# A change to a kernel

A Trainium2 kernel in raw Bass. Each change is traced through the code before it is run; then its result is given, and at the end why.

## The inputs

From the reference program:

~~~python
D_MODEL = 1024
BATCH = 1
SEQ = 256
DEPTH = 1
CHUNK = 64
N_MEM = 256
EPS = 1e-6
NEG_INF = -1e30
N_NORMS = 6
BRANCH_DIM = D_MODEL // 2
N_BRANCH = 3
HEAD_DIM = 64
A_Q_HEADS = BRANCH_DIM // HEAD_DIM
A_KV_HEADS = 2
A_GROUP = A_Q_HEADS // A_KV_HEADS
A_Q_DIM = A_Q_HEADS * HEAD_DIM
A_KV_DIM = A_KV_HEADS * HEAD_DIM
WINDOW = 128
WINDOW_CHUNKS = WINDOW // CHUNK
ATT_BLOCK = 128
SGU_CHUNK = 128
SGU_GROUPS = 4
SGU_DIM = BRANCH_DIM
SGU_GROUP_DIM = SGU_DIM // SGU_GROUPS
POOL_WINDOWS = (2, 4, 8, 16)
POOL_GROUPS = 4
POOL_DIM = BRANCH_DIM
POOL_GROUP_DIM = POOL_DIM // POOL_GROUPS
IN_SIZES = (A_Q_DIM, A_KV_DIM, A_KV_DIM, SGU_DIM, SGU_DIM, POOL_DIM, N_BRANCH * D_MODEL)
IN_DIM = A_Q_DIM + 2 * A_KV_DIM + 2 * SGU_DIM + POOL_DIM + N_BRANCH * D_MODEL
MEM_HEADS = 4
MEM_HEAD_DIM = 128
MEM_DIM = MEM_HEADS * MEM_HEAD_DIM
D_FF = 4 * D_MODEL
DEPTH_2 = 2
N_A = DEPTH_2 // 2
N_B = DEPTH_2 - N_A
N_HEADS = D_MODEL // HEAD_DIM
N_META = 16
BLOCK = 128
CONV_WIDTH = 3
def setup_inputs(seed=0):
    out = dict(first_inputs(seed))
    for name, value in second_inputs(seed + 1).items():
        if name != "x":
            out[name + "_2"] = value
    return out
def setup_inputs(seed=0):
    import zlib
    import numpy as np
    out = dict(_drawn_inputs(seed))
    spreads = {}
    factors = {'attn_sinks': 8.0,
     'norm_mix_g_2': 5.196,
     'norm_ffn_g_2': 4.959,
     'ffn_conv_b_2': 8.0,
     'rw_w1_2': 8.0,
     'rw_w2_2': 8.0,
     'rw_a0_2': 4.356,
     'rw_a1_2': 4.645,
     'rw_a2_2': 4.725,
     'rw_lnx_g_2': 64.0,
     'rw_lnx_b_2': 64.0,
     'kv_norm_g_2': 26.658,
     'final_norm_g_2': 8.082}
    for name, (base, spread) in spreads.items():
        noise = np.random.default_rng([zlib.crc32(name.encode()), seed]).standard_normal(out[name].shape)
        drawn = base * np.exp(spread * noise) if base else spread * noise
        out[name] = __import__('jax').numpy.asarray(drawn.astype(out[name].dtype))
    for name, factor in factors.items():
        out[name] = (out[name] * factor).astype(out[name].dtype)
    return out
~~~

## The kernel

This version passes the check below. Parts that the changes do not touch are left out, as marked.

~~~python
from contextlib import ExitStack
from dataclasses import dataclass
import numpy as np
import concourse.bass as bass
from concourse import mybir
ALU = mybir.AluOpType
ACT = mybir.ActivationFunctionType
F32 = mybir.dt.float32
AX_X = mybir.AxisListType.X
P = 128
D = 1024
KT = D // P
S = 256
META = 16
L = S + META
RING = 8
BLK = 8 * P
EPS = 1e-6
GN_EPS = 64e-5
NEG = -1e30
GB = 4
# ... lines 22 to 46 left out
N_COLS = _n
CH = 64
LEVELS = (2, 4, 8, 16, 32)
NC = 5
def shape_constants():
# ... lines 52 to 70 left out
    for m in LEVELS:
        parts[f"level{m}"] = (h // (2 * m) == t // (2 * m)) & (h % (2 * m) >= m) & (t % (2 * m) < m)
    parts["centre"] = (r == c) - (r // CH == c // CH) / CH
# ... lines 74 to 80 stand in the diff
    t = np.arange(16) + 1
    parts["inv_cnt"] = np.tile(np.concatenate([1.0 / np.minimum(t, w) for w in (2, 4, 8, 16)]), (P, 1))
    at, n = {}, 0
    for k, v in parts.items():
        at[k] = (n, n + v.shape[1])
        n += v.shape[1]
    return np.concatenate([np.asarray(v, np.float32) for v in parts.values()], axis=1), at
CONSTS, CONST_AT = shape_constants()
class Chain:
    def __init__(self, eng, sem):
        self.eng, self.sem, self.n, self.loop = eng, sem, 0, None
    def __call__(self, ins):
        ins.then_inc(self.sem, 1)
# ... lines 94 to 100 left out
class Marks:
    def __init__(self, sem, names):
        self.sem, self.names, self.next = sem, names.split(), 0
    def reach(self, ins, name):
        assert self.names[self.next % len(self.names)] == name, (self.names[self.next], name)
        self.next += 1
        ins.then_inc(self.sem, 1)
    def wait(self, eng, name, it=None):
        n = self.names.index(name) + 1
        eng.wait_ge(self.sem, n if it is None else it * len(self.names) + n)
class Steps:
    def __init__(self, sem, steps):
        self.sem, self.at, n = sem, {}, 0
# ... lines 114 to 116 left out
    def wait(self, eng, name, n=1):
        eng.wait_ge(self.sem, self.at[name] + n)
# ... lines 119 to 147 left out
        self.t, self.width, self.at = tensor, width, 0
# ... lines 149 to 160 left out
def program(nc, stream, x_t, mem_t, meta_t, cols_d, consts_d, sinks_d, ws_t, b_sp, w_pool,
            w1_d, a1_d, g1_d, w2_d, a2_d, g2_d, out_t):
    with ExitStack() as ctx:
        def sem(name):
            return ctx.enter_context(nc.semaphore(name))
        ring = ctx.enter_context(nc.sbuf_tensor("ring", [P, RING, BLK], F32))
        consts = ctx.enter_context(nc.sbuf_tensor("consts", [P, CONSTS.shape[1]], F32))
        cols = ctx.enter_context(nc.sbuf_tensor("cols", [P, N_COLS], F32))
        res = ctx.enter_context(nc.sbuf_tensor("res", [P, KT, L], F32))
        small = ctx.enter_context(nc.sbuf_tensor("small", [P, 64], F32))
        rs = ctx.enter_context(nc.sbuf_tensor("rs", [P, L], F32))
        width = (212863 // 4) - (RING * BLK + CONSTS.shape[1] + N_COLS + KT * L + 64 + L) - 16
        width -= width % 8
        arena = ctx.enter_context(nc.sbuf_tensor("arena", [P, width], F32))
        ps = ctx.enter_context(nc.psum_tensor("ps", [P, 8, 512], F32))
        def const(name, rows=P):
            a, b = CONST_AT[name]
            return consts[0:rows, a:b]
        def col(name, k, rows=P):
            return cols[0:rows, COLS[name] + k:COLS[name] + k + 1]
# ... lines 181 to 185 left out
        ident = const("ident")
# ... lines 187 to 222 left out
        tmp_at = one.at
# ... lines 224 to 238 left out
        act_chain, dve_chain, pool_chain = sem("act_chain"), sem("dve_chain"), sem("pool_chain")
# ... lines 240 to 242 left out
        ev = {}
# ... lines 244 to 298 left out
        def product_at(y, i, p, more=1):
            bank, at = y.place[p]
# ... lines 301 to 312 left out
        kkn, r_y = ar[:, 0], ar[:, 1]
        bb, k2 = bk[:, 0], bk[:, 1]
        vv, gg = two.take(KT, L), two.take(KT, L)
        lw_at = two.at
        lw = two.take(KT, L)
        s16a, s16b = two.take(L), two.take(L)
# ... lines 319 to 321 left out
        two.at = 4 * KT * L
        twa, twa_back, tg1_first, tg0 = two.take(L), two.take(L), two.take(L), s16b
        two.at = lora_at
        wa_now, g1s = two.take(KT, P), two.take(KT, 160)
        wa_back = arena[:, tmp_at:tmp_at + KT * P].rearrange("p (k m) -> p k m", k=KT)
        w2s, a2s = two.take(D), two.take(D)
        g2s, g2t = two.take(D), two.take(D)
        assert two.at <= sq_at
        xx = two.take(KT, L)
        xm = [two.take(KT, L) for _ in range(3)]
        tg1 = xm[1][:, 0, :]
        two.at = lora_at
# ... lines 334 to 336 left out
        two.at = lora_at + KT * (64 + 64 + 160) + 4 * D + 4 * KT * L
        en = two.take(KT, L)
        dec = two.take(KT, NC)
        two.at = chunk_at
# ... lines 341 to 347 left out
        two.at = lw_at
# ... lines 349 to 359 left out
        at = KT * L * 3 + 4 * L + F2 * L
# ... lines 361 to 368 left out
        at = KT * L * 7 + 4 * L + F2 * L
# ... lines 370 to 376 left out
        at = three.at
# ... lines 378 to 421 left out
        lora_mm, head_mm = sem("lora_mm"), sem("head_mm")
        pe2 = Marks(sem("time_mix_pe"), "wa heads_turned g1 kk_sum")
        act2m = Marks(sem("time_mix_act"), "tw heads_kept tg tg1 kk_squared tg1_moved kk_root")
        dve2 = Marks(sem("time_mix_dve"), "wa_summed rk kk_floor kk_inv kkn")
        pool2 = Marks(sem("time_mix_pool"), "heads_scaled wa_scaled")
        y1_sq, hn_raw = sem("y1_squared"), sem("hn_raw")
        y_pe = Steps(sem("y_pe"), "centred_a:4 sum_a:1 spread_a0:1 centred_b:1 spread_a1:1 sum_b:1 spread_a2:1 spread_a3:1 spread_b:1")
        y_act = Steps(sem("y_act"), "squared_a:4 root_a:1 squared_b:1 root_b:1")
        y_dve = Steps(sem("y_dve"), "gated_a:4 var_a:1 inv_a:1 gated_b:1 var_b:1 inv_b:1")
        TA, TB = META + CH * (NC - 2), CH
        PART_A, PART_B = slice(0, TA), slice(TA, L)
# ... lines 433 to 442 stand in the diff
            return t0, META if c == 0 else CH
        def levels_of(c):
            return LEVELS[:3] if c == 0 else LEVELS
# ... lines 446 to 465 left out
        def gps(n, w=L):
            return ps[:, n, 0:w]
# ... lines 468 to 472 left out
        def second_tensor(pe, mm, tiles, total):
# ... lines 474 to 481 left out
            def lora_now_and_back(i):
                for k in (2 * i, 2 * i + 1):
                    mm(gps(4), wa_now[:, k, :], res[:, k, :], k == 0, k == KT - 1)
                    last = mm(gps(5), wa_back[:, k, :], res[:, k, :], k == 0, k == KT - 1)
                return last
            pe.wait_ge(ld_l, 16 * 7)
            pool2.wait(pe, "wa_scaled")
# ... lines 489 to 493 left out
            for i in range(1, 4):
                last = lora_now_and_back(i)
# ... lines 496 to 502 stand in the diff
                for n in range(4):
                    b = FIRST["rw_r"] + n
                    if i == 0:
                        arrived(pe, b)
                    for k in (2 * i, 2 * i + 1):
                        last = mm(gps(n), ring[:, b % RING, k * P:(k + 1) * P], xm[0][:, k, :], k == 0, k == KT - 1)
                    if i == 3:
                        last.then_inc(used, 1)
            def lora_in(m0, m1, bank):
# ... lines 512 to 515 left out
            act2m.wait(pe, "heads_kept")
# ... lines 517 to 521 left out
            pe.sem_inc(ev["lora"], GB)
            def beside(n):
                return 4 + n % GB
            def lora_out(j, bank, freed, w, src, w_b=None, src_b=None):
                n = j % 8
                pe.wait_ge(*freed)
                last = mm(gps(bank), w[:, n * P:(n + 1) * P], src, True, w_b is None)
                if w_b is not None:
                    last = mm(gps(bank), w_b[0:32, n * P:(n + 1) * P], src_b, False, True)
                last.then_inc(lora_mm, 1)
            for n in range(4, KT):
                tiles("rw_r", FIRST["rw_r"] + n, 1, xm[0], L, j0=n)
# ... lines 534 to 545 stand in the diff
                tiles("rw_v", FIRST["rw_v"] + n, 1, xm[2], L, j0=n)
                if n == 0:
                    act2m.wait(pe, "tg1_moved")
                lora_out(16 + n, beside(at), freed, g2s, tg0[:, :], g2t, tg1[0:32, :])
            value_block(0, 0, (ev["lora"], GB + 13))
# ... lines 551 to 578 stand in the diff
            for n in range(5, 8):
                value_block(n, 17 + n, (ev["exp_rk"], n))
            pe.wait_ge(ev["rw_v"], GB + 8)
            pe.wait_ge(ev["exp_rk"], 8)
            pe.wait_ge(ev["lora"], GB + 24)
            chunk_tensor(pe, mm)
            def first_outputs(j, part, freed, g0, slices):
# ... lines 586 to 588 left out
                for k in range(KT):
                    if j == 0:
                        pe.wait_ge(gated, g0 + k // slices + 1)
                    last = mm(ps[:, j, part], ring[:, b % RING, k * P:(k + 1) * P], bb[:, k, part],
                              k == 0, k == KT - 1)
                if freed:
                    last.then_inc(used, 1)
            y_dve.wait(pe, "gated_b")
# ... lines 597 to 603 stand in the diff
                first_outputs(j, PART_B, True, 4, 4)
            pe.sem_inc(ev["rw_o"], GB)
            seven_products(pe, mm, "rw_o")
            def total_of(i, bank):
                pe.wait_ge(sq_added, i + 1)
                at = slice(K0 if i >= 2 else 0, L)
                mm(gps(bank, L - at.start), const("mean"), sqb[:, 0, at], True, False)
                pe.wait_ge(res_sq, 8 * i + 8)
                mm(gps(bank, L - at.start), const("mean"), sqb[:, 7, at], False, True).then_inc(summed, 1)
# ... lines 613 to 663 left out
        def seven_products(pe, mm, name, second=None, only=None, within=None):
# ... lines 665 to 669 left out
            for i in y.pairs() if only is None else (only,):
# ... lines 671 to 674 left out
                for g, n in enumerate(y.groups):
# ... lines 676 to 686 left out
                    for p in ORDER:
                        if p in (6, 7, 3):
                            pe.wait_ge(w_summed, done + {6: 2, 7: 3, 3: 4}[p])
                        bank = y.place[p][0]
# ... lines 691 to 720 left out
        def x_sums(link, tt, name, at=slice(None)):
# ... lines 722 to 727 left out
        def seven_vector(dve, tt, name, quads, then=None, ready=1):
# ... lines 729 to 738 left out
        def chunk_tensor(pe, mm):
# ... lines 740 to 755 left out
            def slope(c):
                bank = 2 * (c % 2)
# ... lines 758 to 860 left out
            def centre_a(i):
                if i == 0:
                    pe.wait_ge(o_copied, NC - 1)
# ... lines 864 to 870 stand in the diff
            slope(1)
            grams(1)
            flip(0)
# ... lines 874 to 947 left out
            centre_a(2)
            centre_a(3)
            keys(4)
# ... lines 951 to 958 stand in the diff
            y_dve.wait(pe, "inv_a")
            spread_a(0)
            pe.wait_ge(o_copied, NC)
            mm(ps[:, 0, :], const("centre"), r_y[:, :, PART_B]).then_inc(y_pe.sem, 1)
# ... lines 963 to 970 stand in the diff
        def keep_busy(pe, mm, n):
            for _ in range(n):
                mm(ps[:, 6, L:512], const("ones"), consts[:, 0:512 - L])
        def z_products(pe, mm, u):
# ... lines 975 to 977 left out
            for i in range(3):
                for p in range(2):
                    r = slice(64 * p, 64 * p + 64)
# ... lines 981 to 1028 left out
        def second_scalar(act, link, f, root):
            cp = nc.scalar.copy
            for i in range(4):
# ... lines 1032 to 1034 left out
                for k in (2 * i, 2 * i + 1):
                    last = f(hnp[:, k, 1:L + 1], res[:, k, :], ACT.Copy, scale=col("mix_g", k))
                last.then_inc(hn_raw, 1)
            root(6, L, which=9)
# ... lines 1039 to 1065 stand in the diff
                    f(ep, cum, ACT.Exp).then_inc(decays_up, 1)
                    f(en, cum, ACT.Exp, scale=-1.0).then_inc(decays_up, 1)
                    f(epre, epre, ACT.Exp).then_inc(decays_up, 1)
                act.wait_ge(ev["rw_k"], GB + n + 1)
# ... lines 1070 to 1082 stand in the diff
            for n in range(KT):
                act.wait_ge(head_mm, KT + n + 1)
                cp(hnp[:, n, 0:L], gps(4 + (14 + n) % GB)).then_inc(ev["exp_rk"], 1)
            for n in range(5, 8):
                value_kept(n)
                lora_kept(16 + n, 4 + (17 + n) % GB)
# ... lines 1089 to 1102 left out
        def residual_scalar(act, f, name, gain, seven):
            for j in range(KT):
# ... lines 1105 to 1109 left out
                f(hf[:, j, at], res[:, j, at], ACT.Copy, scale=col(gain[0], gain[1] + j)).then_inc(res_scaled, 1)
        def ffn_scalar(act, f, root, name, layer, which):
# ... lines 1112 to 1116 left out
            for m in range(F2):
                if m % 2:
                    keep_first_product(act, name + "_up", m)
                for s in (2 * m, 2 * m + 1):
                    act.wait_ge(ev[name + "_up"], GB + s + 1)
                    act.wait_ge(ffm, m0 + m + 1)
                    f(cu[:, s % 4, :], uu[:, s % 4, :], ACT.Identity, scale=cols[:, wc + s:wc + s + 1],
                      bias=cols[:, bc + s:bc + s + 1]).then_inc(ffc, 1)
                act.wait_ge(conv_done, layer * 2 * F2 + 2 * m + 1)
                f(cu[:, (2 * m) % 4, :], cu[:, (2 * m) % 4, :], ACT.Silu).then_inc(ffs, 1)
        def chunk_scalar(act):
            f, cp = nc.scalar.activation, nc.scalar.copy
            def turn(c):
                if c < NC - 1:
# ... lines 1131 to 1133 left out
                    for p in range(2):
                        src = ps[:, 6 + p, :].rearrange("p (q j) -> p q j", q=KT)
                        if c:
                            ins = cp(low[c % 2][:, :, p, :], src)
                        else:
                            ins = f(low[0][:, :, p, :], src, ACT.Copy, scale=const("meta_rows")[:, 0:1])
                        ins.then_inc(low_copied, 1)
# ... lines 1141 to 1143 left out
                for p in range(2):
                    s_ = HALF[1 - p]
                    cp(uv[c % 2][s_, :, p, :], ps[s_, 5, :].rearrange("p (q j) -> p q j", q=KT)).then_inc(v_copied, 1)
            def keys(c):
# ... lines 1148 to 1152 left out
                cp(akv[c % 2], ps[:, 6, :].rearrange("p (q j) -> p q j", q=KT)).then_inc(akv_copied, 1)
            def upper(c):
                act.wait_ge(uu_ready, c + 1)
                cp(uv[c % 2][HALF[1], :, 1, :], ps[HALF[1], 4, :].rearrange("p (q j) -> p q j", q=KT)
                   ).then_inc(u_upper, 1)
            def answer(c):
                t0, w = span_of(c)
                act.wait_ge(o_ready, c + 1)
                cp(ar[:, 1, :, t0:t0 + w], ps[:, 5, :].rearrange("p (q j) -> p q j", q=KT)[:, :, 0:w]
                   ).then_inc(o_copied, 1)
            def squared_a(i):
                y_pe.wait(act, "centred_a", i + 1)
                f(y_sq[:, 2 * i:2 * i + 2, PART_A], ps[:, BANK_A[i], 0:2 * TA].rearrange("p (n t) -> p n t", n=2),
# ... lines 1166 to 1172 stand in the diff
                if c == NC - 1:
                    squared_a(0)
                    squared_a(1)
# ... lines 1176 to 1180 left out
                if c == NC - 1:
                    root("a", PART_A)
                answer(c)
            y_pe.wait(act, "centred_b")
            f(y_sq[:, :, PART_B], ps[:, 0, :].rearrange("p (n t) -> p n t", n=KT), ACT.Square).then_inc(y_act.sem, 1)
            root("b", PART_B)
        def stick_scalar(act, f, t):
            if t < KT:
# ... lines 1189 to 1196 left out
                f(e, e, ACT.Ln, bias=one_c).then_inc(k_ln, 1)
# ... lines 1198 to 1200 left out
        def second_vector(dve, link, v, tt, stt, ts, inverse_root, take):
# ... lines 1202 to 1223 left out
            def take_r(j0, j1):
                for j in range(j0, j1):
                    dve.wait_ge(used, FIRST["rw_r"] + j + 1)
                    cpv(r_y[:, j, :], gps(j % GB)).then_inc(ev["rw_r"], 1)
            pe2.wait(dve, "heads_turned")
            mix(5, 2)
            mix(2, 1)
            take_r(0, 4)
# ... lines 1232 to 1238 stand in the diff
            link(ins)
            tt(epre, cum, lw, ALU.subtract).then_inc(decays_summed, 1)
            for n in range(KT):
                dve.wait_ge(used, FIRST["rw_k"] + n + 1)
                cpv(k2[:, n, :], gps(n % GB)).then_inc(ev["rw_k"], 1)
                dve.wait_ge(ev["rw_k"], GB + n + 1)
                ts(kkn[:, n, :], k2[:, n, :], col("k_k", n), None, ALU.mult)
            link(tt(same_head, ident, const("centre"), ALU.subtract))
            ts(same_head, same_head, 64.0, None, ALU.mult)
            dve.wait_ge(ev["lora"], GB + 16)
            link(stt(out=hnp[:, :, 0:L], in0=bb, scalar=-1.0, in1=col_wide("k_a", 0, KT, L), op0=ALU.add,
                     op1=ALU.mult))
            link(stt(out=k2, in0=hnp[:, :, 0:L], scalar=1.0, in1=k2, op0=ALU.add, op1=ALU.mult))
            for n in range(KT):
                last = stt(out=hnp[:, n, 0:L], in0=r_y[:, n, :], scalar=col("r_k", n), in1=k2[:, n, :], op0=ALU.mult,
# ... lines 1254 to 1265 stand in the diff
            dve.wait_ge(decays_up, 3)
            tt(bb, bb, en, ALU.mult)
            tt(k2, k2, en, ALU.mult)
            stt(out=kkn, in0=kkn, scalar=-1.0, in1=epre, op0=ALU.mult, op1=ALU.mult)
# ... lines 1270 to 1272 left out
            for n in range(KT):
                dve.wait_ge(ev["exp_rk"], n + 1)
                dve.wait_ge(ev["rw_v"], GB + n + 1)
                dve.wait_ge(ev["lora"], GB + 16 + n + 1)
                link(tt(rkv[:, n, :], vv[:, n, :], hnp[:, n, 0:L], ALU.mult))
                stt(out=rkv[:, n, :], in0=rkv[:, n, :], scalar=col("lnx_b", n), in1=gg[:, n, :], op0=ALU.add,
                    op1=ALU.mult)
            def gate(name, src, part, ns):
# ... lines 1281 to 1290 stand in the diff
            def gate_a(i):
                y_act.wait(dve, "squared_a", i + 1)
                gate("a", ps[:, BANK_A[i], 0:2 * TA].rearrange("p (n t) -> p n t", n=2), PART_A, slice(2 * i, 2 * i + 2))
            def outputs_a(i):
                y_pe.wait(dve, f"spread_a{i}")
                outputs(ps[:, SPREAD_A[i], 0:2 * TA].rearrange("p (n t) -> p n t", n=2), PART_A, slice(2 * i, 2 * i + 2))
            chunk_vector(dve, link, v, tt, cpv, gate_a, variance, inverse)
            outputs_a(0)
            y_act.wait(dve, "squared_b")
            gate("b", ps[:, 0, :].rearrange("p (n t) -> p n t", n=KT), PART_B, slice(0, KT))
# ... lines 1301 to 1309 left out
            def add_to_res(name, i):
                for j in range(2):
                    dve.wait_ge(used, FIRST[name] + j + 1)
                    at = tokens(name)
                    tt(res[:, j, at], res[:, j, at], gps(j % GB, L - at.start), ALU.add).then_inc(ev[name], 1)
# ... lines 1315 to 1352 left out
            def quads_scaled(name, i, dst):
# ... lines 1354 to 1366 left out
                tt(dst, dst, over(rs[:, at], 2), ALU.mult).then_inc(ev[name], 2)
# ... lines 1368 to 1382 left out
            for j in range(2):
                dve.wait_ge(used, FIRST["sb_k"] + j + 1)
                tt(kT[:, j, :], gps(4 + j), rs[:, 0:L], ALU.mult).then_inc(ev["sb_k"], 1)
# ... lines 1386 to 1405 left out
            for i in range(4):
                part = hf[:, 2 * i:2 * i + 2, META:L]
                tt(part, part, over(rs[:, META - K0:L2], 2), ALU.mult).then_inc(final, 1)
        def ffn_vector(dve, link, tt, stt, name, layer, quads_scaled):
            b = FIRST[name + "_up"]
            width = L - tokens(name).start
# ... lines 1412 to 1415 left out
            for m in range(F2):
# ... lines 1417 to 1420 left out
                else:
                    for s in (2 * m, 2 * m + 1):
                        dve.wait_ge(used, b + s + 1)
                        tt(uu[:, s % 4, :], gps(3 + 4 * (s % 2), width), rs[:, 0:width], ALU.mult).then_inc(ev[up], 1)
                if m >= F2 - 2:
                    weight_sums(dve, tt, down, 0, m - F2 + 2)
                for s in (2 * m, 2 * m + 1):
                    dve.wait_ge(ffc, layer * 2 * F2 + s + 1)
                    for back, tap in ((1, 1), (2, 0)):
                        at = wc + tap * 2 * F2 + s
                        c = cu[:, s % 4, back:width]
                        ins = stt(out=c, in0=uu[:, s % 4, 0:width - back], scalar=cols[:, at:at + 1], in1=c, op0=ALU.mult,
# ... lines 1433 to 1435 left out
                        else:
                            ins.then_inc(conv_done, 1)
# ... lines 1438 to 1443 left out
        def chunk_vector(dve, link, v, tt, cpv, gate_a, variance, inverse):
            def blocks(bank):
                return ps[:, bank, :].rearrange("p (q j) -> p q j", q=KT)
            ident = over(const("ident64"), KT)
            def grams(c):
                for hq in range(2):
                    dve.wait_ge(gram_ready, 2 * c + hq + 1)
                    for p in range(2):
                        tt(gram[c][:, 4 * hq:4 * hq + 4, p, :],
                           ps[:, 4 + 2 * hq + p, :].rearrange("p (q j) -> p q j", q=4),
                           over(const("causal" if c else "causal0"), 4), ALU.mult).then_inc(gram_masked, 1)
            def slope(c):
# ... lines 1456 to 1461 left out
                tt(tm[c % 2], ysb[c % 2], ident, ALU.add).then_inc(t_added[c % 2], 1)
            def flip(c):
                dve.wait_ge(u_ready[c % 2], past(c, 1) + 1)
                tt(tmt[c], blocks(2 * (c % 2)), ident, ALU.add).then_inc(t_added[c % 2], 1)
            def grow_y(c, m):
# ... lines 1467 to 1469 left out
                tt(ysb[c % 2], blocks(2 * (c % 2)), over(const(f"level{m}"), KT), ALU.mult).then_inc(y_masked[c % 2], 1)
# ... lines 1471 to 1563 left out
        def stick_vector(dve, t, tt, stt, ts, cpv):
            b, c, e = t % 2, (t - 1) % 2, ee[t % 3]
            if t < KT:
# ... lines 1567 to 1580 left out
                ts(ll[b], zs[b], 0.0, None, ALU.max).then_inc(k_l1, 1)
# ... lines 1582 to 1597 left out
        def _(sp):
# ... lines 1599 to 1629 left out
        def _(pe):
            def mm(out, lhs, rhs, start=True, stop=True):
                return nc.tensor.matmul(out, lhs, rhs, start=start, stop=stop)
# ... lines 1633 to 1656 left out
            def slice_done(part, whole, which, k):
                if k in (0, 2, 4):
                    pe.wait_ge(part, 3 * which[0] + k // 2 + 1)
# ... lines 1660 to 1679 left out
            mm(ps[:, 4, 0:S], const("mean"), y1[:, 0, :]).then_inc(summed, 1)
# ... lines 1681 to 1772 left out
            mm(ps[:, 0, 0:S], const("mean"), sq[:, 7, :], False, True).then_inc(summed, 1)
# ... lines 1774 to 1776 left out
            for j in range(4):
# ... lines 1778 to 1784 left out
                if j == 1:
# ... lines 1786 to 1788 left out
                    mm(ps[:, 4, 0:S], const("mean"), sq[:, 1, :], False, True).then_inc(summed, 1)
# ... lines 1790 to 1851 left out
            pe.wait_ge(mm_y, 1)
            mem_out(0, 0, 8)
            tail_dve.wait(pe, "mem_done")
# ... lines 1855 to 1860 stand in the diff
            total_ym(1)
            for j in range(2, UH):
                up_half(j, 0)
            for j in range(UH):
                up_half(j, 1)
            def total_hf():
                pe.wait_ge(rooted, 7)
                tail_dve.wait(pe, "hf_added")
                mm(ps[:, 7, 0:S], const("mean"), sq[:, 0, :], True, False)
                mm(ps[:, 7, 0:S], const("mean"), sq[:, 1, :], False, True).then_inc(tail_pe.sem, 1)
# ... lines 1871 to 1893 left out
        def _(act):
            link = Chain(act, act_chain)
            f = nc.scalar.activation
            def root(bank, t, scale=1.0, which=0):
                act.wait_ge(summed, which)
                f(rs[:, 0:t], ps[:, bank, 0:t], ACT.Sqrt, bias=eps_c, scale=scale).then_inc(rooted, 1)
            act.dma_start(merged, x_t).then_inc(ld_x, 16)
            act.dma_start(consts[:, 0:3 * P], consts_d[:, 0:3 * P]).then_inc(ld_c, 16)
# ... lines 1902 to 1906 left out
            act.dma_start(consts[:, 3 * P:], consts_d[:, 3 * P:]).then_inc(ld_rest, 16)
# ... lines 1908 to 1927 left out
            def gate_up(i):
                act.wait_ge(ev["gate"], 2 * (i + 1))
                f(gates[:, 2 * i:2 * i + 2, :].rearrange("p a (b t) -> p (a b) t", b=2), QUADS["gate"][i % 2][:, 4:8, :],
                  ACT.Sigmoid).then_inc(gates_up, 1)
# ... lines 1932 to 1979 left out
            for j in range(KT):
# ... lines 1981 to 1983 left out
                f(y1[:, j, :], y1[:, j, :], ACT.Copy, scale=col("g_norm", 8 + j)).then_inc(tail_act.sem, 1)
# ... lines 1985 to 1990 left out
            for i in range(4):
                tail_dve.wait(act, "res_out", i + 1)
                for k in (2 * i, 2 * i + 1):
                    f(h[:, k, :], xr[:, k, :], ACT.Copy, scale=col("g_norm", 16 + k)).then_inc(tail_act.sem, 1)
# ... lines 1995 to 1998 left out
            for e in range(8):
                act.wait_ge(mm_m, e // 4 + 1)
                ins = f(msc[:, e, :], ps[:, 4 + e // 2, (e % 2) * 256:(e % 2) * 256 + 256], ACT.Exp,
                        bias=small[:, 16 + e:17 + e], scale=128 ** -0.5, accum_out=small[:, 24 + e:25 + e])
                ins.then_inc(mm_p, 1)
# ... lines 2004 to 2016 left out
            def root_ym(hh):
                act.wait_ge(summed, 6 + hh)
                f(rs[:, HALVES[hh]], ps[:, 6 + hh, 0:P], ACT.Sqrt, bias=eps_c).then_inc(rooted, 1)
            def scaled_hf(hh):
                for k in range(KT):
                    tail_dve.wait(act, ("res_ym0", "res_ym1")[hh], k // 4 + 1)
                    f(h[:, k, HALVES[hh]], xr[:, k, HALVES[hh]], ACT.Copy,
                      scale=col("g_norm", 32 + k)).then_inc(tail_act.sem, 1)
# ... lines 2025 to 2055 left out
        def _(dve):
            link = Chain(dve, dve_chain)
            v = nc.vector
            tt, stt, ts = v.tensor_tensor, v.scalar_tensor_tensor, v.tensor_scalar
# ... lines 2060 to 2079 left out
            for i in range(4):
                c = slice(2 * i, 2 * i + 2)
                tt(h[:, c, :], hu[:, c, :], over(rs[:, 0:S], 2), ALU.mult).then_inc(norm_part if i < 3 else normed, 1)
            for j in range(4):
                dve.wait_ge(used, FIRST["in"] + j + 1)
                tt(qkv[:, j, :], ps[:, 4 + j, 0:S], rs[:, 0:S], ALU.mult).then_inc(ev["qfirst"], 1)
# ... lines 2086 to 2112 left out
            tt(memn, memn, over(rs[:, 0:S], KT), ALU.mult).then_inc(normed0, 1)
# ... lines 2114 to 2116 left out
            for r in range(2):
# ... lines 2118 to 2122 left out
                for q in range(8 // per):
                    ins = stt(out=sc[:, per * q:per * q + per, :],
# ... lines 2125 to 2130 left out
                ts(m, m, -1.0, None, ALU.mult).then_inc(at_m, 1)
# ... lines 2132 to 2150 left out
            tt(sv, sv, over(rs[:, 0:S], 4), ALU.mult).then_inc(arms_dve.sem, 1)
# ... lines 2152 to 2166 left out
            for u in range(24):
# ... lines 2168 to 2175 left out
                else:
                    tt(tmp[:, br, :], g, src, ALU.mult).then_inc(ev["branch"], 1)
                    dve.wait_ge(ev["branch"], GB + u + 1)
                    ins = tt(merged[:, n, :], merged[:, n, :], tmp[:, br, :], ALU.add)
                    if u < 23:
                        link(ins)
                    else:
                        ins.then_inc(merged_done, 1)
# ... lines 2184 to 2187 left out
            for j in range(KT):
                dve.wait_ge(used, FIRST["out"] + j + 1)
                v.tensor_copy(y1[:, j, :], ps[:, j % GB, 0:S]).then_inc(ev["out"], 1)
                if j >= 2:
                    tail_act.wait(dve, "out", 2 * j - 1)
                    ins = tt(sq[:, 0, :], sq[:, 0, :], sq[:, j - 1, :], ALU.add)
                    if j < KT - 1:
                        link(ins)
                    else:
                        ins.then_inc(tail_dve.sem, 1)
# ... lines 2198 to 2208 left out
            for j in range(4):
                tail_pe.wait(dve, "queries", j + 1)
                tt(qm[:, j, :], ps[:, j, 0:S], rs[:, 0:S], ALU.mult).then_inc(ev["mem_q"], 1)
            for c in range(2):
# ... lines 2213 to 2217 left out
                ts(m, m, -(128 ** -0.5), None, ALU.mult).then_inc(mm_m, 1)
            for c in range(2):
# ... lines 2220 to 2222 left out
                part = msc[:, 4 * c:4 * c + 4, :]
                tt(part, part, tot.unsqueeze(2).to_broadcast([P, 4, 2 * P]), ALU.mult).then_inc(mm_n, 1)
# ... lines 2225 to 2316 left out
        def _(pool):
# ... lines 2318 to 2320 left out
            for n in (4, 2, 1):
                ins = g.tensor_tensor(y1[:, 0:n, :], y1[:, 0:n, :], y1[:, n:2 * n, :], ALU.add)
                if n > 1:
                    link(ins)
                else:
                    ins.then_inc(mem_added, 1)
# ... lines 2327 to 2333 left out
            inv = const("inv_cnt").rearrange("p (a b) -> p a b", a=4)
            for k in range(4):
# ... lines 2336 to 2338 left out
                ins = g.tensor_tensor(pcp[:, k, META:L], src[:, k, META:L], pcp[:, k, META:L], ALU.subtract)
                if k < 3:
                    link(ins)
                else:
# ... lines 2343 to 2349 stand in the diff
                at = COLS["rw_mix"] + 8 * which
                back, now = small[:, 16 + 16 * n:24 + 16 * n], small[:, 24 + 16 * n:32 + 16 * n]
                link(g.tensor_tensor(back, gain, cols[:, at:at + KT], ALU.mult))
                link(g.tensor_tensor(now, gain, back, ALU.subtract))
            for n in range(2):
                half = slice(64 * n, 64 * n + 64)
                back, now = [small[:, 16 + 16 * n + x:24 + 16 * n + x].unsqueeze(2).to_broadcast([P, KT, 64])
                             for x in (0, 8)]
                link(g.tensor_tensor(wa_back[:, :, half], wa_now[:, :, half], back, ALU.mult))
                ins = g.tensor_tensor(wa_now[:, :, half], wa_now[:, :, half], now, ALU.mult)
# ... lines 2360 to 2378 left out
def kernel(**a):
# ... lines 2380 to 2384 left out
    heads = np.arange(512).reshape(2, 4, 64).transpose(1, 0, 2).reshape(-1)
# ... lines 2386 to 2412 left out
    ins = {
        "stream": stream, "x_t": feature_tiles(a["x"][0]), "mem_t": feature_tiles(a["mem"][0]),
        "meta_t": feature_tiles(a["meta_tokens_2"]), "cols": np.ascontiguousarray(cols),
        "consts": CONSTS, "sinks": np.tile(a["attn_sinks"], (P, 1)),
# ... lines 2417 to 2430 left out
~~~

## The check

Each version is built for the chip and then run in the instruction-level simulator with its race detector on. The run must end, and the outputs must be finite and agree with the reference within bounds. A version can fail by a data race, a semaphore race, a deadlock, NaN or inf, wrong values, a read of memory that it has not written, or a refusal by the build. The simulator fills memory that was never written with NaN and refuses most reads of bytes that still belong to an earlier tile.

## Change 1, to the kernel above

~~~diff
--- before.py
+++ after.py
@@ -74,7 +74,8 @@
     heads = (2 * np.arange(KT)[None, :, None] + r[:, :, None] // 64) == np.arange(16)[None, None, :]
     parts["to_head"] = heads.reshape(P, KT * 16)
     back = np.zeros((P, KT, P))
-    back[:16] = heads.transpose(2, 1, 0)
+    for n in range(KT):
+        back[32 * (n % 4):32 * (n % 4) + 16, n] = heads[:, n].T
     parts["from_head"] = back.reshape(P, KT * P)
     parts["strict_neg"] = np.where(r < c, 0.0, NEG)
     parts["meta_rows"] = np.repeat(h < META, 8, axis=1)
@@ -433,10 +434,15 @@
         BANK_A, SPREAD_A = (2, 3, 0, 1), (2, 3, 7, 6)
         rkv, y_sq, same_head = en, k2, w2s[:, 0:P]
         head_at = lora_at + KT * (64 + 64 + 160) + 4 * D + 5 * KT * L + KT * NC
-        assert head_at + 6 * P <= width
+        assert head_at + 2 * P <= width
+        def head_rows(n, rows=16):
+            return slice(32 * (n % 4), 32 * (n % 4) + rows)
+        def to_heads(n):
+            a = CONST_AT["to_head"][0] + n * 16
+            return consts[:, a:a + 32]
         def scaled_heads(n):
-            return (arena[:, head_at + n * P:head_at + (n + 1) * P] if n < 6 else rs[:, (n - 6) * P:(n - 5) * P])[0:16, :]
-        heads_by_gain = arena[:, tmp_at + KT * P:tmp_at + KT * P + KT * 16].rearrange("p (n h) -> p n h", n=KT)
+            return arena[head_rows(n), head_at + n // 4 * P:head_at + (n // 4 + 1) * P]
+        heads_by_gain = arena[:, tmp_at + KT * P:tmp_at + KT * P + KT * 16]
         HALF = [slice(0, CH), slice(CH, P)]
         def span_of(c):
             t0 = 0 if c == 0 else META + CH * (c - 1)
@@ -496,7 +502,9 @@
             pe2.reach(last, "wa")
             pe.wait_ge(rooted, 9)
             for n in range(KT):
-                last = nc.tensor.transpose(ps[0:16, 6 + n // 4, (n % 4) * P:(n % 4 + 1) * P], heads_by_gain[:, n, :], ident)
+                rows = 32 if n < KT - 1 else 16
+                last = mm(ps[head_rows(n, rows), 6, n // 4 * P:(n // 4 + 1) * P],
+                          heads_by_gain[:, 16 * n:16 * n + rows], ident)
             pe2.reach(last, "heads_turned")
             for i in range(4):
                 pe.wait_ge(mix_part, i + 1)
@@ -534,12 +542,14 @@
                 if n == 4:
                     act2m.wait(pe, "tg1")
                 for j in (2 * n - 8, 2 * n - 7):
-                    lora_out(j, beside(j), (ev["lora"], j + 1), w2s[0:64, :], twa[0:64, :])
+                    pe.wait_ge(ev["lora"], 2 * j + 2)
+                    for at, w in ((0, w2s), (1, a2s)):
+                        r = slice(64 * at, 64 * at + 64)
+                        mm(gps(beside(2 * j + at)), w[r, j * P:(j + 1) * P], twa[r, :]).then_inc(lora_mm, 1)
             pe.wait_ge(ev["rw_r"], GB + 8)
             pe.wait_ge(mixed, 2)
             for n in range(KT):
                 tiles("rw_k", FIRST["rw_k"] + n, 1, xm[1], L, j0=n)
-                lora_out(8 + n, beside(n), (ev["lora"], 8 + n + 1), a2s[64:P, :], twa[64:P, :])
             pe.wait_ge(ev["rw_k"], GB + 8)
             pe.wait_ge(mixed, 3)
             def value_block(n, at, freed):
@@ -551,28 +561,27 @@
             act2m.wait(pe, "kk_squared")
             pe.wait_ge(ev["lora"], GB + 14)
             for n in range(KT):
-                last = mm(ps[0:16, beside(1), 0:L], const("to_head")[:, n * 16:(n + 1) * 16], xx[:, n, :],
-                          n == 0, n == KT - 1)
+                last = mm(ps[head_rows(n, 32), beside(1), 0:L], to_heads(n), xx[:, n, :], n < 4, n >= 4)
             pe2.reach(last, "kk_sum")
             value_block(1, 2, (ev["lora"], GB + 15))
             value_block(2, 3, (ev["lora"], GB + 16))
             dve2.wait(pe, "kk_inv")
-            for n in range(KT):
-                if n == 1:
-                    dve2.wait(pe, "kk_floor")
-                elif n < 4:
-                    pe.wait_ge(ev["lora"], GB + 17 + (n + 1) // 2)
-                else:
-                    pe.wait_ge(ev["exp_kk"], n - 3)
-                mm(gps(beside(4 + n)), const("from_head")[0:16, n * P:(n + 1) * P], s16a[0:16, :]).then_inc(head_mm, 1)
-            value_block(3, 12, (ev["exp_kk"], 5))
-            value_block(4, 13, (ev["exp_kk"], 6))
+            def spread_kk(n, slot, freed):
+                pe.wait_ge(*freed)
+                mm(gps(beside(slot)), const("from_head")[head_rows(n), n * P:(n + 1) * P], s16a[head_rows(n), :]
+                   ).then_inc(head_mm, 1)
+            for n in range(4):
+                spread_kk(n, 4 + n, (dve2.sem, 2) if n < 2 else (ev["lora"], GB + 17 + (n + 1) // 2))
+            value_block(3, 8, (ev["exp_kk"], 1))
+            for n in range(4, KT):
+                spread_kk(n, 5 + n, (ev["exp_kk"], n - 2) if n < 7 else (ev["lora"], GB + 20))
+            value_block(4, 13, (ev["exp_kk"], 5))
             dve2.wait(pe, "rk")
             for n in range(KT):
-                if n < 2:
-                    pe.wait_ge(ev["exp_kk"], 7 + n)
-                elif n < 4:
-                    pe.wait_ge(ev["lora"], GB + 18 + n)
+                if n < 3:
+                    pe.wait_ge(ev["exp_kk"], 6 + n)
+                elif n == 3:
+                    pe.wait_ge(ev["lora"], GB + 21)
                 else:
                     pe.wait_ge(ev["exp_rk"], n - 3)
                 mm(gps(beside(14 + n)), same_head, hnp[:, n, 0:L]).then_inc(head_mm, 1)
@@ -597,7 +606,7 @@
             first_outputs(0, PART_A, False, 0, 2)
             y_dve.wait(pe, "inv_b")
             for n in range(KT):
-                last = mm(ps[:, 5, n * TB:(n + 1) * TB], scaled_heads(n), s16a[0:16, PART_B])
+                last = mm(ps[:, 5, n * TB:(n + 1) * TB], scaled_heads(n), s16a[head_rows(n), PART_B])
             last.then_inc(y_pe.sem, 1)
             first_outputs(1, PART_A, False, 0, 2)
             for j in range(2):
@@ -864,7 +873,7 @@
                 mm(ps[:, BANK_A[i], 0:2 * TA], const("centre"), r_y[:, 2 * i:2 * i + 2, PART_A]).then_inc(y_pe.sem, 1)
             def spread_a(i):
                 for n in (2 * i, 2 * i + 1):
-                    last = mm(ps[:, SPREAD_A[i], (n % 2) * TA:(n % 2 + 1) * TA], scaled_heads(n), s16a[0:16, PART_A])
+                    last = mm(ps[:, SPREAD_A[i], (n % 2) * TA:(n % 2 + 1) * TA], scaled_heads(n), s16a[head_rows(n), PART_A])
                 last.then_inc(y_pe.sem, 1)
             grams(0)
             slope(0)
@@ -951,8 +960,7 @@
             recall(4)
             y_act.wait(pe, "squared_a", 4)
             for n in range(KT):
-                last = mm(ps[0:16, 7, 0:TA], const("to_head")[:, n * 16:(n + 1) * 16], y_sq[:, n, PART_A],
-                          n == 0, n == KT - 1)
+                last = mm(ps[head_rows(n, 32), 7, 0:TA], to_heads(n), y_sq[:, n, PART_A], n < 4, n >= 4)
             last.then_inc(y_pe.sem, 1)
             solve(4)
             answer(4)
@@ -963,8 +971,7 @@
             spread_a(1)
             y_act.wait(pe, "squared_b")
             for n in range(KT):
-                last = mm(ps[0:16, 4, 0:TB], const("to_head")[:, n * 16:(n + 1) * 16], y_sq[:, n, PART_B],
-                          n == 0, n == KT - 1)
+                last = mm(ps[head_rows(n, 32), 4, 0:TB], to_heads(n), y_sq[:, n, PART_B], n < 4, n >= 4)
             last.then_inc(y_pe.sem, 1)
             spread_a(2)
             spread_a(3)
@@ -1039,27 +1046,24 @@
             dve2.wait(act, "wa_summed")
             act2m.reach(f(twa[0:64, :], twa[0:64, :], ACT.Tanh), "tw")
             pe2.wait(act, "heads_turned")
-            for n in range(KT):
-                last = cp(scaled_heads(n), ps[0:16, 6 + n // 4, (n % 4) * P:(n % 4 + 1) * P])
-            act2m.reach(last, "heads_kept")
+            cp(arena[:, head_at:head_at + P], ps[:, 6, 0:P])
+            act2m.reach(cp(arena[0:112, head_at + P:head_at + 2 * P], ps[0:112, 6, P:2 * P]), "heads_kept")
             pe2.wait(act, "g1")
             act2m.reach(f(tg0, ps[:, 6, 0:L], ACT.Sigmoid), "tg")
             act2m.reach(f(tg1_first[0:32, :], ps[0:32, 7, 0:L], ACT.Sigmoid), "tg1")
             def lora_kept(j, bank):
                 act.wait_ge(lora_mm, j + 1)
-                n = j % 8
-                if j < 8:
-                    ins = f(lw[:, n, :], gps(bank), ACT.Sigmoid, bias=col("w0", n))
-                elif j < 16:
-                    ins = f(bb[:, n, :], gps(bank), ACT.Sigmoid, bias=col("a0", n))
+                if j < 16:
+                    n = j // 2
+                    ins = f((bb if j % 2 else lw)[:, n, :], gps(bank), ACT.Sigmoid, bias=col("a0" if j % 2 else "w0", n))
                 else:
-                    ins = cp(gg[:, n, :], gps(bank))
+                    ins = cp(gg[:, j - 16, :], gps(bank))
                 ins.then_inc(ev["lora"], 1)
             def value_kept(n):
                 act.wait_ge(used, FIRST["rw_v"] + n + 1)
                 cp(vv[:, n, :], gps(n % GB)).then_inc(ev["rw_v"], 1)
-            for n in range(KT):
-                lora_kept(n, 4 + n % GB)
+            for j in range(16):
+                lora_kept(j, 4 + j % GB)
             for n in range(KT):
                 if n == 2:
                     act.wait_ge(decays_summed, 1)
@@ -1070,13 +1074,12 @@
                 last = f(xx[:, n, :], k2[:, n, :], ACT.Square, scale=col("k_k", n))
                 if n == KT - 1:
                     act2m.reach(last, "kk_squared")
-                lora_kept(8 + n, 4 + n % GB)
             act.wait_ge(used, FIRST["rw_k"] + 8)
             act2m.reach(cp(tg1[0:32, :], tg1_first[0:32, :]), "tg1_moved")
             value_kept(0)
             lora_kept(16, 4)
             dve2.wait(act, "kk_floor")
-            act2m.reach(f(s16a[0:16, :], s16a[0:16, :], ACT.Sqrt), "kk_root")
+            act2m.reach(f(s16a, s16a, ACT.Sqrt), "kk_root")
             for n, at in ((1, 2), (2, 3), (3, 12), (4, 13)):
                 value_kept(n)
                 lora_kept(16 + n, 4 + at % GB)
@@ -1166,7 +1169,7 @@
                   ACT.Square).then_inc(y_act.sem, 1)
             def root(name, part):
                 y_dve.wait(act, "var_" + name)
-                f(s16a[0:16, part], s16a[0:16, part], ACT.Sqrt).then_inc(y_act.sem, 1)
+                f(s16a[:, part], s16a[:, part], ACT.Sqrt).then_inc(y_act.sem, 1)
             f(small[0:16, 60:61], small[0:16, 0:1], ACT.Sqrt)
             for c in range(NC):
                 turn(c)
@@ -1232,7 +1235,7 @@
             pe2.wait(dve, "g1")
             mix(3, 2)
             take_r(4, KT)
-            dve.wait_ge(ev["lora"], GB + 8)
+            dve.wait_ge(ev["lora"], GB + 15)
             link(ts(lw, lw, -float(np.exp(-0.5)), None, ALU.mult))
             for q in range(KT):
                 ins = v.tensor_tensor_scan(cum[:, q, :], const("scan"), lw[:, q, :], 0.0, ALU.mult, ALU.add)
@@ -1254,12 +1257,12 @@
                            op1=ALU.mult)
             dve2.reach(last, "rk")
             pe2.wait(dve, "kk_sum")
-            dve2.reach(ts(s16a[0:16, :], ps[0:16, 5, 0:L], 1e-24, None, ALU.max), "kk_floor")
+            dve2.reach(ts(s16a, ps[:, 5, 0:L], 1e-24, None, ALU.max), "kk_floor")
             act2m.wait(dve, "kk_root")
-            dve2.reach(v.reciprocal(s16a[0:16, :], s16a[0:16, :]), "kk_inv")
+            dve2.reach(v.reciprocal(s16a, s16a), "kk_inv")
             for n in range(KT):
                 dve.wait_ge(head_mm, n + 1)
-                tt(kkn[:, n, :], kkn[:, n, :], gps(4 + (4 + n) % GB), ALU.mult).then_inc(ev["exp_kk"], 1)
+                tt(kkn[:, n, :], kkn[:, n, :], gps(4 + (n if n < 4 else n + 1) % GB), ALU.mult).then_inc(ev["exp_kk"], 1)
             dve.wait_ge(ev["exp_kk"], 8)
             dve2.reach(tt(bb, kkn, bb, ALU.mult), "kkn")
             dve2.wait(dve, "kkn")
@@ -1281,10 +1284,10 @@
                 tt(kkn[:, ns, part], src, gg[:, ns, part], ALU.mult).then_inc(y_dve.sem, 1)
             def variance(name, bank, part, t):
                 y_pe.wait(dve, "sum_" + name)
-                ts(s16a[0:16, part], ps[0:16, bank, 0:t], 1.0 / 64, GN_EPS, ALU.mult, ALU.add).then_inc(y_dve.sem, 1)
+                ts(s16a[:, part], ps[:, bank, 0:t], 1.0 / 64, GN_EPS, ALU.mult, ALU.add).then_inc(y_dve.sem, 1)
             def inverse(name, part):
                 y_act.wait(dve, "root_" + name)
-                v.reciprocal(s16a[0:16, part], s16a[0:16, part]).then_inc(y_dve.sem, 1)
+                v.reciprocal(s16a[:, part], s16a[:, part]).then_inc(y_dve.sem, 1)
             def outputs(src, part, ns):
                 link(tt(kkn[:, ns, part], kkn[:, ns, part], src, ALU.mult))
                 tt(bb[:, ns, part], kkn[:, ns, part], rkv[:, ns, part], ALU.add).then_inc(gated, 1)
@@ -1855,6 +1858,8 @@
             mem_out(1, 0, 4)
             total_ym(0)
             mem_out(1, 4, 8)
+            for _ in range(7):
+                mm(ps[:, 5, 0:240], const("ones"), consts[:, 0:240])
             up_half(0, 0)
             up_half(1, 0)
             tail_dve.wait(pe, "ym_taken3")
@@ -2343,7 +2348,7 @@
                     ins.then_inc(pl_w, 1)
             pool.wait_ge(ld_l, 16 * 7)
             pool.wait_ge(ev["down"], 2)
-            pool2.reach(g.tensor_tensor(heads_by_gain, const("to_head").rearrange("p (n h) -> p n h", n=KT),
+            pool2.reach(g.tensor_tensor(heads_by_gain.rearrange("p (n h) -> p n h", n=KT), const("to_head").rearrange("p (n h) -> p n h", n=KT),
                                         col_wide("lnx_g", 0, KT, 16), ALU.mult), "heads_scaled")
             gain = cols[:, COLS["mix_g"]:COLS["mix_g"] + KT]
             for n, which in enumerate((1, 4)):
~~~

### Trace

1. The hunks in order:
- `from_head` rows move to `32*(n%4)`.
- `head_rows`, `to_heads`, `scaled_heads` and a flat `heads_by_gain` are defined; the `rs` tail is no longer used.
- `heads_turned` becomes eight matmuls into bank 6.
- w and a lora products are interleaved in `lora_mm`, `ev["lora"]`, banks 4 to 7.
- The a products leave the rw_k loop.
- `kk_sum` uses four quadrants of bank 5; the kk spreads get new slots and waits.
- The rk waits change.
- The y spreads (banks 2, 3, 7, 6 and 5) and y sums (banks 7 and 4) use quadrants.
- ACT copies heads twice, evicts 16 loras first, and takes roots over 128 rows.
- DVE waits `GB + 15`, works on full `s16a`, and reads changed banks.
- Seven filler matmuls go into bank 5.
- Pool gets a rearranged view.

2. Head layout. `heads[:, n].T` is [16, P] and fits the slot. Head h of block n sits at row `32*(n%4)+h`. The sum writes `ps[head_rows(n, 32), ...]` from `to_heads(n)`, whose columns 0..15 are block n's heads, so head 2n lands on the same row. Blocks n and n+4 share a quadrant but use different h. Layouts agree.

3. Are the extra 16 columns harmful? For n=0..6 they are the next block's mask, so rows 16..31 receive sums of squares. For n=7 they are the first 16 `from_head` columns, the next constant part, with ones only on partition 0. All results are nonnegative and finite. Rows with zero sum become 1e-24, root 1e-12, reciprocal 1e12, and meet a zero weight. The y path adds `GN_EPS`. No NaN.

4. Flags: `n < 4, n >= 4`. Trips 0..3 start quadrants 0..3; trips 4..7 accumulate. The Trainium skill (PSUM) puts a `first_mm` clear on the bank times the quadrants written, so n=1 does not clear quadrant 0. Trip 4 adds to trip 0 and trip 7 to trip 3. All 128 rows are written before `ts(s16a, ps[:, 5, 0:L], ...)`.

5. Head turning. Four blocks fill all rows of columns 0:128. Blocks 4..6 fill rows 0..95 of 128:256 and block 7, with `rows = 16`, fills 96..111. The second copy takes `ps[0:112, 6, P:2 * P]`, exactly what is written. A matmul by `ident` gives heads.T. The later start in a quadrant clears bits, not finished data. PE reuses bank 6 after the `heads_kept` wait. `scaled_heads(7)` reads rows 96..111, all copied. The area shrinks from 6P to 2P, so space closes.

6. Lora ring. With J = 2j + at, the bank is 4 + J%4. Reuse needs J-4 evicted: `ev["lora"]` at 4 + (J-3) = J+1. For the pair the larger need is 2j+2, which is the wait. j=0 waits 2 against the seed of 4; j=3 waits 8, so J=3 is evicted; j=7 waits 16, so J=11 is evicted. w and a use row tiles 0 and 64 in different banks. `twa` rows 64..127 come from `wa_summed`, which ACT awaited before `tw`; PE waits on `tg1`, a later mark.

7. Consumers. `lora_kept` sends even J to `lw` and odd J to `bb`. The last `lw` is J=14, count GB+15, which is DVE's wait. `bb` is read after GB+16. `bb` is now written during rw_r. Could an earlier tenant be live? The definition of `bk` is left out; the printed `two.at = 4 * KT * L` puts `twa` over `vv`, past `ar` and `bk` if they lead. Nothing printed reads bb then. `value_kept(0)` overwrites `twa` only after all 16 evictions.

8. Deadlock? ACT's sixteen evictions need only `lora_mm`. PE's rw_r trips need `take_r`, which precedes DVE's GB+15 wait. The squares for n=0,1 need rw_k evictions that follow `decays_summed` on DVE. No cycle.

9. Bank reuse afterwards: value 0 in bank 4 waits GB+13 (J=12); kk_sum in bank 5 GB+14; values 1 and 2 in banks 6 and 7 GB+15 and GB+16. Spreads 0..3 use banks 4..7. For n<2 `(dve2.sem, 2)` is weak, but `kk_inv` is already awaited: `kk_floor` freed bank 5, and ACT evicted lora 16 before `kk_root`. Spreads 2 and 3 wait GB+18 and GB+19, loras 17 and 18. Value 3 (slot 8, bank 4) waits exp_kk 1. Spreads 4, 5, 6 (banks 5, 6, 7) wait 2, 3, 4. Spread 7 (slot 12, bank 4) waits GB+20, lora 19. Value 4 (bank 5) waits 5.

10. DVE reads `4 + (n if n < 4 else n + 1) % GB`: 4,5,6,7,5,6,7,4, matching PE. ACT's list (3,12),(4,13) gives banks 4 and 5. rk trips 0,1,2 (banks 6, 7, 4) wait exp_kk 6, 7, 8; trip 3 (bank 5) waits GB+21, lora 20. The total on `head_mm` stays 16.

11. y sums now cover all rows of banks 7 and 4. Other tenants: bank 7's `low` copies stop at c=3, and `upper(4)` reads bank 4 before `squared_b` on ACT. Intermediate chunk code is left out. Rows 0..15 of quadrant 0 were already overwritten there, and the printed `low` copies of bank 7 use all rows.

12. Row tiles. `spread_a(i)` writes two products into one bank from rows 32*(n%4), e.g. 0 and 32, all output quadrants, back to back. The part-B spread puts eight into bank 5. The Trainium skill (PSUM) says writes from different row tiles into one bank × quadrant at once raise a collision on silicon. The columns are disjoint, so no bytes are shared, and PE matmuls complete in program order. Whether the simulator models this collision is not shown by any printed line. It stays as the main hazard. The kk spreads avoid it with distinct banks for neighbouring products and with the waits of step 9 where a bank is reused.

13. Operand rules: starts at 0/32/64/96, K=16 or 128, M=16 or 32, DVE with one PSUM input, both operands starting at partition 0. Legal.

14. Filler: `mm(ps[:, 5, 0:240], const("ones"), consts[:, 0:240])`, shape 240 within 512, finite, no increment. It follows the `mm_y` and `mem_done` waits, after the bank 4..7 score reads by ACT. The banks of `mem_out` and `up_half` are left out, so a live bank 5 reader cannot be excluded; printed `root_ym` reads banks 6 and 7.

15. Weighing: counts, banks and layouts close exactly. What remains is the row-tile bank sharing of step 12, as B, then the bank 5 filler, also B. The riskiest new data access is spread 7 in bank 4, closed by `(ev["lora"], GB + 20)`. The forecast is a pass, with B as the alternative.

Verdict before the run: it passes the check (chance of passing: 66 in 100).

### Result

The version failed with a data race.

~~~text
RaceCondition: Single-core race (core 0)
WRITE(arena) without proper synchronization with prior op READ(arena) which is Activation instruction #248, but this WRITE is only synchronized with Activation instructions through #247.
Prior Instruction I-8860 : ACT Activation wait:S[ev_rw_k]>=5 out=[dt.float32@arena_set+26688:[[38376, 128], [1, 272]]] in=[dt.float32@arena_set+6528:[[38376, 128], [1, 272]], 0, dt.float32@cols_set+160:[[568, 128], [1, 1]], 0] func=ActivationFunctionType.Square 
Current Instruction I-10906 : DVE TensorScalarPtr wait:S[dve_chain]>=169 out=[dt.float32@arena_set+6528:[[38376, 128], [1, 2176]]] in=[dt.float32@arena_set+15776:[[38376, 128], [273, 8], [1, 272]], 1, dt.float32@arena_set+6528:[[38376, 128], [1, 2176]]] op0=AluOpType.add reverse0=False op1=AluOpType.mult reverse1=False apply_transpose=False is_tensor_scalar_addr=False is_scalar_tensor_tensor=True is_tensor_tensor_scan=False negate_second_output=False  update:S[dve_chain]++1
~~~

## Trying a fix

The message sets ACT #248, the Square that reads `k2[:, 0, :]` after `S[ev_rw_k]>=5`, against the later DVE write of all of `k2`: 2176 is `KT * L`, and both start at 6528. DVE is ordered after ACT only through #247. Before that write DVE waits `ev["lora"]` at `GB + 16`. Formerly `lora_kept(8 + n, ...)` followed each Square, so this count covered all eight. The new `for j in range(16)` evicts every w and a product before the first Square, so count 20 is reached with all eight reads open. A repair must order the `k2` rewrite after the eighth Square. `kk_squared` marks it; waiting there leaves the early evictions intact. The other printed `lora` waits guard banks, `lw`, `bb` or `gg`, and `kk_sum` already waits on `kk_squared`.

~~~diff
--- before.py
+++ after.py
@@ -1252,4 +1252,5 @@
             link(stt(out=hnp[:, :, 0:L], in0=bb, scalar=-1.0, in1=col_wide("k_a", 0, KT, L), op0=ALU.add,
                      op1=ALU.mult))
+            act2m.wait(dve, "kk_squared")
             link(stt(out=k2, in0=hnp[:, :, 0:L], scalar=1.0, in1=k2, op0=ALU.add, op1=ALU.mult))
             for n in range(KT):
~~~

The mark rises on the Square for n = 7, so all eight reads finish before DVE rewrites `k2`. It cannot deadlock on printed lines: ACT needs only `decays_summed` and the `rw_k` evictions, both earlier on DVE. No count or space changes. Remaining risks are products from different row tiles sharing a bank, and the filler in bank 5, whose neighbours are partly left out. The kk, rk and y waits close when recounted, so a pass is likely. Chance of passing: 83 in 100.

The patched version failed with a data race.

~~~text
PsumBankConflict: PSUM bank conflict (core 0): PE WRITE(ps) and the earlier PE WRITE(ps) both use PSUM bank 2, partitions 0-31, and nothing orders them: the earlier instruction is PE instruction #4199 and engine PE is only synchronized with PE instructions through #4166. PSUM collision: two Tensor Engine matmuls from different row tiles (stationary operands at SBUF partitions 0 and 32, tiling mode 32x128) write the same PSUM bank quadrant (partitions 0-127 and 0-127) without ordering. The PE array runs different row tiles of one tiling mode concurrently; on trn2 this is NRT error 1004 (PSUM_COLLISION) at 4 or more fp32 columns per matmul and silently wrong sums at 1-2 columns. Order the two with a semaphore wait, or put them on different banks. (neuron-cc's scheduler fences such pairs, in a pass concourse does not run; Tile serializes the accesses to each PSUM bank.)
[cut]
~~~

### A second try, on top of the first

The run shows the `k2` race gone and a second fault that it hid, the hazard that step 12 of the trace left open. Both instructions are PE writes to bank 2, with stationary operands at partitions 0 and 32; PE is ordered only through #4166, the earlier write is #4199. In `spread_a(0)`, `SPREAD_A[0]` is 2 and `scaled_heads(0)`, `scaled_heads(1)` now start at rows 0 and 32; before the change both started at row 0. Queue order and disjoint columns do not order row tiles of one tiling mode that write one bank and quadrant. The same slip stands in the other three `spread_a` pairs and in the eight part B products in bank 5. Here PE can wait on the earlier product wherever the row tile changes within one of these banks. Part B fills all 512 columns, so waits keep every bank and reader. Pairing n with n + 4, which share a row tile, leaves three waits there. The rest of the message is cut.

~~~diff
--- before.py
+++ after.py
@@ -427,4 +427,5 @@
         pool2 = Marks(sem("time_mix_pool"), "heads_scaled wa_scaled")
         y1_sq, hn_raw = sem("y1_squared"), sem("hn_raw")
+        y_rows = sem("y_rows")
         y_pe = Steps(sem("y_pe"), "centred_a:4 sum_a:1 spread_a0:1 centred_b:1 spread_a1:1 sum_b:1 spread_a2:1 spread_a3:1 spread_b:1")
         y_act = Steps(sem("y_act"), "squared_a:4 root_a:1 squared_b:1 root_b:1")
@@ -606,5 +607,8 @@
             first_outputs(0, PART_A, False, 0, 2)
             y_dve.wait(pe, "inv_b")
-            for n in range(KT):
+            for n in (0, 4, 1, 5, 2, 6, 3, 7):
+                if n in (1, 2, 3):
+                    last.then_inc(y_rows, 1)
+                    pe.wait_ge(y_rows, 4 + n)
                 last = mm(ps[:, 5, n * TB:(n + 1) * TB], scaled_heads(n), s16a[head_rows(n), PART_B])
             last.then_inc(y_pe.sem, 1)
@@ -874,4 +878,7 @@
             def spread_a(i):
                 for n in (2 * i, 2 * i + 1):
+                    if n % 2:
+                        last.then_inc(y_rows, 1)
+                        pe.wait_ge(y_rows, i + 1)
                     last = mm(ps[:, SPREAD_A[i], (n % 2) * TA:(n % 2 + 1) * TA], scaled_heads(n), s16a[head_rows(n), PART_A])
                 last.then_inc(y_pe.sem, 1)
~~~

Part A raises `y_rows` to 1, 2, 3, 4 and part B to 5, 6, 7, each awaited by PE before the next row tile writes that bank. Every increment comes from a product already issued, so no deadlock follows, and `y_pe` still rises only on each group's last product. One semaphore is added. The bank 5 filler and a further row-tile neighbour in a left-out part remain possible faults, but a pass is more likely. Chance of passing: 83 in 100.

The patched version passed the check.

The run confirms both orderings together, and the filler passed with them; the patched version was not run on a chip. The seven `y_rows` waits cure the bank sharing without surplus order, since each stands at a row-tile change within one bank. They give up the overlap of those neighbouring products. The first try's "The kk, rk and y waits close when recounted" is false for y: `spread_a` and part B had no waits between their row tiles.

## Why change 1 failed

A semaphore count orders only what precedes its increment; that rule comes from the code and the first message. Before the change, the in-order position of `lora_kept(8 + n, 4 + n % GB)` directly after Square n protected `k2`, although the wait names only the evictions.

The Trainium skill (architecture overview) says that engines run in parallel and meet only through semaphores. On a chip a late Square could read the rescaled `k2` and give a wrong norm. ACT also has the three decay activations to run between Squares, so this is possible, not certain (not run).

The second rule is that products from different row tiles of one tiling mode may not write one bank and quadrant unordered: completion in program order does not keep their writes apart in time. It comes from the second message and from the skill page that step 12 names. Before the change, the `[0:16, :]` rows kept all the spreads on one row tile.

The trace in hindsight. Step 7 went wrong. It listed the consumers of the evicted data, `lw` and `bb`, and for the second said only "bb is read after GB+16". It did not ask what else that count had protected. The removed `lora_kept` line and the `k2` write two instructions after the wait are both printed. Step 8 quoted the Squares, but only to look for a cycle. Step 15's "counts, banks and layouts close exactly" was therefore too wide.

Step 13 is also false: "K=16 or 128" omits the lora products of w and a, whose K is 64, and "M=16 or 32" omits the lora products and the spreads, whose M is 128.

Step 12 found the second fault, in both `spread_a` and the part B spread, and left open whether the simulator models it. The second run shows that it does. Step 15 ranked it first and still forecast a pass. The bank 5 filler of step 14 stayed in the patched version, which passed, so the check found no fault in it there.

To carry over. When evictions are moved ahead of other work on an in-order engine, recheck every wait on their semaphore for the reads and writes that used to sit between the increments, above all reads of a buffer that the waiter then overwrites in place. When stationary operands move to different row tiles of one tiling mode, order the products that share a bank and an output quadrant by a semaphore wait or an explicit drain, or give them different banks; queue order is not enough.
